# A change to a kernel

A Trainium2 kernel in raw Bass. Each change is traced through the code before it is run; then its result is given, and at the end why.

## The inputs

From the reference program:

~~~python
D_MODEL = 1024
BATCH = 1
SEQ = 128
DEPTH = 1
DEC_BATCH = 1
DEC_SEQ = 1024
PAST_LEN = 128
GRID_W = 64
D_MIX = D_MODEL
D_POOL = D_MIX // 2
POOL_WINDOWS = (2, 4, 8, 16)
POOL_GROUP = D_POOL // len(POOL_WINDOWS)
D_SSM = D_MIX - D_POOL
SSM_P = 16
SSM_G = D_SSM // SSM_P
SSM_N = 64
D_FF = 4 * D_MODEL
EPS = 1e-6
kernel_name = "hybrid_pool_s5_dit_prefix_step"
F32 = jnp.float32
_drawn_inputs = setup_inputs
def setup_inputs(seed: int = 0) -> dict:
    key = jax.random.key(seed)
    ks = iter(jax.random.split(key, 40))
    def nrm(shape, scale):
        return jax.random.normal(next(ks), shape, F32) * scale
    n_idx = jnp.arange(SSM_N, dtype=F32)
    return {
        "x_prompt": nrm((BATCH, SEQ, D_MODEL), 1.0),
        "x_sample": nrm((DEC_BATCH, DEC_SEQ, D_MODEL), 1.0),
        "state_ssm": nrm((DEC_BATCH, DEPTH, 2, SSM_G, SSM_N, 2), 0.3),
        "c": nrm((DEC_BATCH, D_MODEL), 1.0),
        "c_ctx": nrm((D_MODEL,), 1.0),
        "norm_mix": 1.0 + nrm((DEPTH, D_MODEL), 0.02),
        "norm_mlp": 1.0 + nrm((DEPTH, D_MODEL), 0.02),
        "w_ada": nrm((DEPTH, D_MODEL, 6 * D_MODEL), 0.5 * D_MODEL ** -0.5),
        "b_ada": nrm((DEPTH, 6 * D_MODEL), 0.02),
        "w_in": nrm((DEPTH, D_MODEL, D_MIX), D_MODEL ** -0.5),
        "w_out": nrm((DEPTH, D_MIX, D_MODEL), D_MIX ** -0.5),
        "pool_w": nrm((DEPTH, len(POOL_WINDOWS), POOL_GROUP, POOL_GROUP), POOL_GROUP ** -0.5),
        "pool_scale": 1.0 + nrm((DEPTH, D_POOL), 0.1),
        "ssm_a_re": -0.5 + nrm((DEPTH, 2, SSM_G, SSM_N), 0.01),
        "ssm_a_im": math.pi * n_idx + nrm((DEPTH, 2, SSM_G, SSM_N), 0.01),
        "ssm_log_dt": jax.random.uniform(next(ks), (DEPTH, 2, SSM_G), F32,
                                         math.log(1e-3), math.log(1e-1)),
        "ssm_b_re": nrm((DEPTH, 2, SSM_G, SSM_N, SSM_P), (0.5 / SSM_P) ** 0.5),
        "ssm_b_im": nrm((DEPTH, 2, SSM_G, SSM_N, SSM_P), (0.5 / SSM_P) ** 0.5),
        "ssm_c_re": nrm((DEPTH, 2, SSM_G, SSM_P, SSM_N), (0.5 / SSM_N) ** 0.5),
        "ssm_c_im": nrm((DEPTH, 2, SSM_G, SSM_P, SSM_N), (0.5 / SSM_N) ** 0.5),
        "ssm_d": nrm((DEPTH, SSM_G, SSM_P), 1.0),
        "ssm_w_glu": nrm((DEPTH, D_SSM, D_SSM), D_SSM ** -0.5),
        "w_mlp1": nrm((DEPTH, D_MODEL, D_FF), D_MODEL ** -0.5),
        "w_mlp2": nrm((DEPTH, D_FF, D_MODEL), D_FF ** -0.5),
        "norm_out": 1.0 + nrm((D_MODEL,), 0.02),
    }
def setup_inputs(seed=0):
    import zlib
    import numpy as np
    out = dict(_drawn_inputs(seed))
    spreads = {}
    factors = {'state_ssm': 4.738,
     'norm_mix': 3.119,
     'norm_mlp': 6.582,
     'pool_scale': 2.874,
     'ssm_a_re': 4.353,
     'ssm_c_re': 5.579,
     'ssm_c_im': 5.411,
     'norm_out': 2.856}
    for name, (base, spread) in spreads.items():
        noise = np.random.default_rng([zlib.crc32(name.encode()), seed]).standard_normal(out[name].shape)
        drawn = base * np.exp(spread * noise) if base else spread * noise
        out[name] = __import__('jax').numpy.asarray(drawn.astype(out[name].dtype))
    for name, factor in factors.items():
        out[name] = (out[name] * factor).astype(out[name].dtype)
    return out
~~~

## The kernel

This version passes the check below. Parts that the changes do not touch are left out, as marked.

~~~python
import concourse.bass as bass
from concourse import mybir
F32 = mybir.dt.float32
F32R = mybir.dt.float32r
ALU = mybir.AluOpType
ACT = mybir.ActivationFunctionType
P = 128
D = 1024
KB = D // P
LAT, CTX = 1024, 128
T = LAT + CTX
TT = T // P
TG = 384
# ... lines 14 to 16 left out
CH = CL + CC
NR, NK = 16, CH // 16
KL = CL // 16
G, N, SP = 32, 64, 16
Q = 2 * G
# ... lines 22 to 28 left out
PITCH = GW + 8
PADDED = 31 * PITCH + 8
FLAT_CTX = ROWS * PITCH + 8
FLAT = FLAT_CTX + CTX + 8
GB = G // 2
# ... lines 34 to 45 left out
KBYTE = 1024
RESERVED = 16 * KBYTE + 128
def build(nc, x_prompt, x_sample, state_ssm, vectors, w_ada, b_ada, w_in, w_out, pool_w, ssm_a_re, ssm_a_im, ssm_log_dt, ssm_b_re, ssm_b_im, ssm_c_re, ssm_c_im, ssm_d,
          ssm_w_glu, w_mlp1, w_mlp2, norm_out, inv_count, y_prompt, y_sample, new_state):
    V, S, PE, GP = nc.vector, nc.scalar, nc.tensor, nc.gpsimd
    def at(name, shape, offset, dt=F32):
        return nc.alloc_sbuf_tensor_at(name, list(shape), dt, offset=offset)
    R_X, R_W, R_RAW, R_A, R_U, R_P, R_S, R_C = (RESERVED + k * 512 for k in (0, 144, 208, 240, 304, 340, 376, 395))
    XH = at("x_hi", [P, KB, T], R_X, F32R)
    XL = at("x_lo", [P, KB, T], R_X + 36 * KBYTE, F32R)
# ... lines 56 to 61 stand in the diff
    HT0 = [at(f"h_tile{i}", [P, KB, P], o) for i, o in enumerate((R_S, R_P, R_P + 10 * KBYTE))]
    BIAS0 = at("ada_bias0", [1, 2048], R_P)
    ROW0 = [at("ada_row0", [2, 512], R_P + 8 * KBYTE), at("ada_row1", [2, 512], R_X)]
    BX = at("b_re_im", [P, Q, SP], R_P + 10 * KBYTE)
    BY = at("b_im_re", [P, Q, SP], R_P + 14 * KBYTE)
# ... lines 67 to 83 left out
    B1 = at("b_bar", [P, Q, SP], R_C)
    PR = at("pow_re", [P, L + 1, Q], R_C + 4096)
    PI = at("pow_im", [P, L + 1, Q], R_C + 6400)
    ID = at("identity", [P, P], R_C + 8704)
    AQ = at("a8_im_signed", [P, Q], R_C + 9216)
    ADA = [at(f"ada_cols{i}", [P, 2, KB], R_C + 9728 + 64 * i) for i in range(4)]
    COL = at("vector_cols", [P, 36], R_C + 9984)
    CONST = at("constants", [P, 4], R_C + 10144)
    EPSB, CSG, ONE = CONST[:, 0:1], CONST[:, 1:2], CONST[0:1, 2:4]
# ... lines 93 to 95 left out
    PROJ = [at(f"proj{i}", [P, L, CH], R_U + 9216 + i * 4608) for i in range(2)]
    WB = [at("to_state_a", [P, 2, GB, P], R_A), at("to_state_b", [P, 2, GB, P], R_W + 16 * KBYTE)]
    U = [at(f"u_chunks{i}", [P, GB, CH], R_U + i * 9216) for i in range(2)]
# ... lines 99 to 105 stand in the diff
    KK = [[t_[:, 0:8], t_[:, 8:16]] for t_ in (KKA, KKB)]
    Y = [at(f"y_chunks{i}", [P, GB, CH], R_U + i * 9216) for i in range(2)]
    C1 = at("c_signed", [P, Q, SP], R_A + 6 * KBYTE)
    C2 = at("c_turned", [P, Q, SP], R_A + 10 * KBYTE)
    TPQ = at("fold_pq", [P, 1152], R_S)
# ... lines 111 to 118 stand in the diff
    POOL = at("pool_in", [P, 4, T], R_A + 14336)
    PB = [at(f"sums{i}", [P, PADDED], R_X + 8960 * i) for i in range(2)]
    RZ = at("column_sums", [P, PADDED], R_X + 36 * KBYTE)
    PAD0 = at("padded", [P, FLAT], R_X + 36 * KBYTE + 8960)
    CTXB = at("ctx_sums", [P, CTX], R_X + 36 * KBYTE + 14144)
    PWS = at("pool_w_sb", [P, 4, P], R_X + 36 * KBYTE + 15872)
    INV = at("inv_count_b", [P, T], R_S + 4608)
    ACC = at("acc", [P, TT, D], R_U)
    YR = at("y_rows", [P, 4, T], R_U)
    YH = at("y_hi", [P, 4, TG], R_A, F32R)
    YL = at("y_lo", [P, 4, TG], R_A + 6 * KBYTE, F32R)
# ... lines 130 to 132 left out
    GBT = at("gate_b", [P, 2, D], R_C)
# ... lines 134 to 137 left out
    FH = at("f_hi", [P, 2, T], R_A, F32R)
    FL = at("f_lo", [P, 2, T], R_A + 9 * KBYTE, F32R)
# ... lines 140 to 148 left out
    BANK = [nc.alloc_psum_tensor(f"bank{i}", [P, 512], F32) for i in range(8)]
# ... lines 150 to 152 left out
    GD = scratch("gates", (2, 2, D))
    names = ["raw0", "raw1", "raw2", "raw3", "ada_used", "w_hi", "w_split", "mm_act", "mm_dve", "ev_act",
             "ev_dve", "vec_in", "dtab_in", "b_in", "bias0_in", "xt0", "xt1", "xt2", "xt3", "xt4", "xt5", "xt6", "xt7", "xt8", "id_ready", "id_zero", "sgn_ready",
             "dve", "powers", "chain", "silu_done", "ada_mm", "row_ready", "ada_cols",
             "tab_dt", "tab_e", "tab_th", "tab_sin", "sq", "root", "xn", "tr", "aff_d", "aff_a", "h_hi", "h_lo",
             "st_in", "in_mm", "in_ev", "in_part", "ud_w0", "ud_w1", "ud_w2", "ud_w3", "u_in0", "u_in1", "u_in2", "u_in3", "u_gp0", "u_gp1", "u_gp2", "u_gp3",
             "wbt", "wbt_mm", "wb_ready", "st_mm", "st_part", "st_act", "st_even", "pair_mm", "rot", "rows", "down_mm", "st_dve", "cs_in", "c_ready", "dd_in", "dd_ready",
             "pad_zero", "rz_zero", "pad_act", "pad_read", "inv_in", "inv_read", "pooled", "pw_in", "map_mm", "map_ev",
             "ca_ready", "kk_mm", "kk_ready", "loc_in0", "loc_in1", "filled", "cx_h", "y_mm", "y_ev", "yd_w0", "yd_w1", "yd_w2", "yd_g0", "yd_g1", "yk0", "yk1", "yk2", "yr0", "yr1", "yr2",
             "row2", "cols2", "gates_w", "acts", "part_ev", "gated", "xt_in0", "xt_in1", "xc_in", "root_inv", "gb_in", "y_split_hi", "y_split", "so", "so_hi",
# ... lines 163 to 168 stand in the diff
    u_gp = [[s.u_gp0, s.u_gp1], [s.u_gp2, s.u_gp3]]
    loc_in = [s.loc_in0, s.loc_in1]
# ... lines 171 to 174 left out
    N_ADA0, N_IN, N_ADA2, N_HALF, N_GLU = 16, 8, 2 * (KB + 1), 4, 2
    FIRST_IN = N_ADA0
# ... lines 177 to 180 left out
    FIRST_MLP = FIRST_OUT1 + N_HALF
    W_GLU, W_OUT2, W_OUT1, W1 = N_IN, N_IN + N_GLU, N_IN + N_GLU + N_HALF, N_IN + N_GLU + 2 * N_HALF
# ... lines 183 to 190 stand in the diff
        if w < W_OUT2:
            return GLUW[w - W_GLU]
# ... lines 193 to 196 left out
    ada_v = w_ada[0].rearrange("(k p) n -> p k n", p=P)
# ... lines 198 to 209 left out
    def turn_banks(t):
        return (BANK[4], BANK[5]) if t % 2 == 0 else (BANK[6], BANK[7])
# ... lines 212 to 235 left out
    def in_order(ap):
        return ap.rearrange("p (k r j) -> p k r j", r=NR, j=L)
    def u_dst(b, h, j):
        return U[b][j * SP:(j + 1) * SP, 8 * h:8 * h + 8, :]
    def u_src(b, h, j):
        i = 2 * b + h
        return UD[i * P:(i + 1) * P, j * CH:(j + 1) * CH].rearrange("(g p) t -> p g t", p=SP)
# ... lines 243 to 248 left out
        return BANK[4 + n % 4] if n < 8 else BANK[5 + (n - 8) % 3]
    @block.sync
# ... lines 251 to 260 stand in the diff
                sp.wait_ge(s.ada_used, N_ADA0 + m - FIRST_ADA2 + 1)
            else:
                sp.wait_ge(s.w_split, W_GLU + m - FIRST_GLU + 1)
        def load(n, dst, src):
# ... lines 265 to 271 stand in the diff
            if k < KB:
                load_ada(n, part, k)
            else:
                load(n, RAW[n % 4][0:1, :], b_ada[:, part * D:(part + 1) * D])
        def load_in(i):
            n = FIRST_IN + i
            load(n, RAW[n % 4][:].rearrange("p (k f) -> p k f", k=KB), in_v[:, :, IN_MB[i] * P:(IN_MB[i] + 1) * P])
        def load_u(b, h):
            sp.wait_ge(uds[2 * b + h], 16)
            for j in range(0, L, 2):
                sp.dma_start(u_dst(b, h, j), u_src(b, h, j)).then_inc(u_in[b][h], 16)
        sp.dma_start(COL[:], vectors[:]).then_inc(s.vec_in, 16)
        for i in range(N_ADA0):
            load_ada(i, PARTS[i // KB], i % KB)
# ... lines 286 to 299 left out
        def store_y(b, h):
            sp.wait_ge(s.y_ev, 2 * (8 * b + 4 * (h + 1)))
# ... lines 302 to 306 left out
        def load_y(ks, g):
            q = (s.yr0, s.yr1, s.yr2)[g]
            for k in ks:
                dst = YR[:, k, :]
                if g < 2:
                    sp.dma_start(lat_j3(dst[:, g * TG:(g + 1) * TG]), yds[:, k, 3 * g:3 * g + 3, 0:CL]).then_inc(q, 16)
                else:
                    sp.dma_start(lat_j3(dst[:, 2 * TG:LAT]), yds[:, k, 6:8, 0:CL]).then_inc(q, 16)
                    sp.dma_start(dst[:, LAT:T].rearrange("p (j c) -> p j c", c=CC), yds[:, k, :, CL:CH]).then_inc(q, 16)
# ... lines 316 to 322 left out
        sp.wait_ge(yd_w[0], 16 * 2 * L)
        sp.wait_ge(s.y_mm, 8)
# ... lines 325 to 328 left out
        sp.wait_ge(yd_w[2], 16 * L // 2)
        sp.wait_ge(yd_g[1], 16 * L // 2)
        sp.wait_ge(s.y_mm, 16)
# ... lines 332 to 335 left out
        sp.wait_ge(s.fin_ready, 1)
        sp.dma_start(new_state[0, 0].rearrange("d g n r -> (d g) (n r)"), STO[:].rearrange("q n r -> q (n r)")).then_inc(s.fin_out, 16)
        for i in range(N_HALF):
            load_rows(FIRST_OUT1, 0, i)
        def load_mlp(i, f0, col):
# ... lines 341 to 345 left out
            sp.dma_start(dst, src).then_inc(raw_in[n % 4], 16)
        for i in range(4):
            sp.wait_ge(s.w_split, W1 + i - 4 + 1)
            load_mlp(i, slice((i - 2) * P, (i - 1) * P) if i >= 2 else None, slice(0, FC))
        sp.wait_ge(s.acc, 14)
        sp.dma_start(XT[0][:], x_prompt[:]).then_inc(s.xc_in, 16)
        with sp.Fori(1, NFC) as ch:
            for i in range(4):
                sp.wait_ge(s.w_split, ch * 4 + (W1 + i - 4 + 1))
                load_mlp(i, bass.ds(ch * FC + (i - 2) * P, P) if i >= 2 else None, bass.ds(ch * FC, FC))
        for n, t in enumerate(FINAL_ORDER):
            sp.wait_ge(s.y_final, n + 1)
            if t < L:
                sp.dma_start(ys_v[:, t, :], ACC[:, t, :]).then_inc(s.out_w, 16)
            else:
                sp.dma_start(y_prompt[:], ACC[:, t, :]).then_inc(s.out_w, 16)
        sp.wait_ge(s.out_w, 16 * TT)
        sp.wait_ge(s.fin_out, 16)
    @block.gpsimd
    def _(gp):
        GP.memset(ID[:], 0.0).then_inc(s.id_zero, 1)
        gp.wait_ge(s.id_zero, 1)
        GP.affine_select(out=ID[:], in_=ID[:], compare_op=ALU.not_equal, fill=1.0, base=0, pattern=[[-1, P]],
                         channel_multiplier=1).then_inc(s.id_ready, 1)
        gp.wait_ge(s.id_ready, 1)
        GP.memset(SGN[0:N, :], -1.0).then_inc(s.sgn_ready, 1)
        gp.wait_ge(s.sgn_ready, 1)
        GP.memset(SGN[N:P, :], 1.0).then_inc(s.sgn_ready, 1)
        gp.wait_ge(s.sgn_ready, 2)
        GP.memset(ONE[:], 1.0).then_inc(s.sgn_ready, 1)
        for t in range(TT):
            if t:
                gp.wait_ge(s.ada_used, t)
            if t < L:
                gp.dma_start(XS[t][:], xs_v[:, t, :]).then_inc(x_in[t], 16)
            else:
                gp.dma_start(XS[t][:], x_prompt[:]).then_inc(x_in[t], 16)
        def power_chain():
# ... lines 384 to 392 left out
            for i in range(6):
# ... lines 394 to 398 left out
                next_(GP.tensor_tensor(dr, dr, di, ALU.subtract))
                next_(GP.tensor_tensor(di, sr, si, ALU.mult))
                next_(GP.tensor_scalar(di, di, 2.0, None, ALU.mult))
                sr, si = AR_[i][:], AI_[i][:]
            for p0, own, other in ((0, 0, 1), (N, 1, 0)):
                half = slice(p0, p0 + N)
                next_(GP.tensor_scalar(COEF[half, own, :], PR[half, L, :], 1.0, None, ALU.mult))
                next_(GP.tensor_scalar(COEF[half, other, :], AQ[half, :], 1.0, None, ALU.mult))
                next_(GP.tensor_scalar(ID2[half, :], ID[half, half], 1.0, None, ALU.mult))
# ... lines 408 to 410 left out
            for j in range(1, L, 2):
                gp.dma_start(u_dst(b, h, j), u_src(b, h, j)).then_inc(u_gp[b][h], 16)
# ... lines 413 to 418 stand in the diff
            GP.tensor_tensor(DD[:], DD[:], ID[0:SP, 0:SP].unsqueeze(1).to_broadcast([SP, G, SP]), ALU.mult).then_inc(s.dd_ready, 1)
        gp.wait_ge(s.st_mm, 16)
# ... lines 421 to 426 left out
        def turn_local(b, h):
            gp.wait_ge(s.kk_ready, 8 * b + 4 * (h + 1))
            gp.wait_ge(s.down_mm, 8)
            kv = KK[b][h].rearrange("p g e c -> p g (e c)")
            for j in range(L):
                gp.dma_start(LOC[b][j * SP:(j + 1) * SP, 8 * h:8 * h + 8, :], kv[:, :, (L - 1 - j) * SP:(L - 1 - j) * SP + P])\
# ... lines 433 to 437 left out
            gp.dma_start(INV[:], inv_count[gi].partition_broadcast(P)).then_inc(s.inv_in, 16)
        for b in range(2):
# ... lines 440 to 453 stand in the diff
                load_counts(1)
            gp.wait_ge(s.y_ev, 2 * (8 + 4 * (h + 1)))
            g0 = GB + 8 * h
            for j in range(1, L, 2):
                gp.dma_start(yd[:, g0:g0 + 8, j * CH:(j + 1) * CH], Y[1][j * SP:(j + 1) * SP, 8 * h:8 * h + 8, :])\
# ... lines 459 to 472 left out
        for t in range(TT):
# ... lines 474 to 477 left out
            for n in range(2):
                gp.wait_ge(s.gated, 2 * t + n + 1)
                half = slice(n * 512, n * 512 + 512)
                GP.tensor_tensor(ACC[:, t, half], ACC[:, t, half], XT[t % 2][:, half], ALU.add).then_inc(s.acc, 1)
# ... lines 482 to 487 left out
        with gp.Fori(0, NFC - 1) as ch:
            for i in range(18):
# ... lines 490 to 492 left out
                GP.tensor_tensor(a, a, BT[i % 4][:], ALU.add).then_inc(s.acc, 1)
    @block.scalar
    def _(act):
# ... lines 496 to 499 left out
        for k in range(2):
            part = PARTS[k]
            act.dma_start(BIAS0[:, k * D:(k + 1) * D], b_ada[:, part * D:(part + 1) * D]).then_inc(s.bias0_in, 16)
# ... lines 503 to 515 left out
        def stats(t, src, dump, base):
            S.activation(dump, src, ACT.Square, accum_out=STAT[0][:, t:t + 1]).then_inc(s.sq, 1)
            act.wait_ge(s.sq, base + t + 1)
            S.activation(STAT[1][:, t:t + 1], STAT[0][:, t:t + 1], ACT.Sqrt, bias=EPSB[:], scale=1.0 / D).then_inc(s.root, 1)
        def affine(t, ht, ada, base):
            cond = 0 if t < L else 1
            act.wait_ge(s.tr, base + t + 1)
            n = len(ht)
            if base + t >= n:
                act.wait_ge(s.h_lo, base + t - n + 1)
            for k in range(4, KB):
                S.activation(ht[t % len(ht)][:, k, :], turn_banks(t)[1][:, (k - 4) * P:(k - 3) * P], ACT.Identity,
                             scale=ADA[ada][:, cond, k:k + 1], bias=ADA[ada + 1][:, cond, k:k + 1]).then_inc(s.aff_a, 1)
        def round_hi(t, ht, base):
            act.wait_ge(s.aff_a, 4 * (base + t + 1))
            act.wait_ge(s.aff_d, 4 * (base + t + 1))
            S.activation(XH[:, :, t * P:(t + 1) * P], ht[t % len(ht)][:], ACT.Copy).then_inc(s.h_hi, 1)
        def split_hi(w, n):
            raw_landed(act, n)
            if w < N_IN:
                if w >= 2:
                    act.wait_ge(s.in_mm, IN_END[w - 2] + 1)
                elif w == 1:
                    act.wait_ge(s.tr, 4)
# ... lines 540 to 552 left out
            S.activation(w_split_bufs(w)[0][:], RAW[n % 4][:], ACT.Copy).then_inc(s.w_hi, 1)
        act.wait_ge(s.tabs, 2)
        def first_row(part, hf):
            n = 2 * part + hf
            act.wait_ge(s.ada_mm, part + 1)
            if n >= 2:
                act.wait_ge(s.ada_cols, n - 1)
            for i in range(2):
                j = 2 * hf + i
                S.activation(ROW0[hf][:, 256 * i:256 * i + 256], BANK[part][32 * j:32 * j + 2, 0:256], ACT.Copy).then_inc(s.row_ready, 1)
# ... lines 563 to 584 left out
        def project(a):
            i, g = IN_SEQ[a]
            act.wait_ge(s.in_mm, a + 1)
# ... lines 588 to 612 left out
        def states_out(i):
# ... lines 614 to 618 left out
            S.activation(H[b][:, q:q + 2, 1:NR, :], body, ACT.Copy).then_inc(s.st_part, 1)
            S.activation(E[b][:, q:q + 2, :], edge, ACT.Copy).then_inc(s.st_act, 1)
        def even_out(i):
# ... lines 622 to 625 left out
            S.activation(H[1][:, q:q + 2, 1:NR:2, :], src[:, :, 0:NR:2, :] if d == 0 else src[:, :, NR - 1::-2, :], ACT.Copy).then_inc(s.st_even, 1)
        def odd_out(i):
# ... lines 628 to 632 left out
            S.activation(H[1][:, q:q + 2, 2:NR:2, :], body, ACT.Copy).then_inc(s.st_part, 1)
# ... lines 634 to 656 left out
        def pad(gi):
            if gi == 0:
                act.wait_ge(s.pad_zero, 1)
# ... lines 660 to 666 left out
        def ada_row(part, hf):
# ... lines 668 to 670 left out
            act.wait_ge(s.ada_used, N_ADA0 + (KB + 1) * (part - 1))
            if part == 2:
                act.wait_ge(s.in_mm, 24)
# ... lines 674 to 680 left out
            if part in (2, 5):
                act.wait_ge(s.row2, 2 * (n + 1))
                act.dma_start(GD[0 if part == 2 else 1, :, hf * 512:hf * 512 + 512], row).then_inc(s.gates_w, 16)
        def ada_col(part, hf):
            act.wait_ge(s.cols2, 2 * (part - 3) + hf + 1)
            cols = BANK[4 + part % 2][:, 256 + 8 * hf:264 + 8 * hf].rearrange("p (k a) -> p a k", a=2)
            S.activation(ADA[3 if part == 3 else 2][:, :, 4 * hf:4 * hf + 4], cols, ACT.Copy).then_inc(s.acts, 1)
        def kernels_out(b, i):
            h, jj = i // 4, i % 4
# ... lines 690 to 692 left out
            S.activation(KK[b][h][:, jj:8:4].rearrange("p n e c -> p n (e c)"),
                         BANK[6 + h][32 * jj:32 * jj + SP, 0:480].rearrange("p (n f) -> p n f", n=2), ACT.Copy).then_inc(s.kk_ready, 1)
# ... lines 695 to 808 left out
        for t in range(1, TT + LAG + 1):
# ... lines 810 to 812 left out
            if u < TT:
                act.wait_ge(s.acc, 2 * (u + 1))
                if u >= 2:
                    act.wait_ge(s.tr, TT + u - 1)
# ... lines 817 to 819 left out
            if u < TT:
                act.wait_ge(s.root_inv, u + 1)
                S.activation(XN[u % 2][:], ACC[:, u, :], ACT.Copy, scale=STAT[2][:, u:u + 1]).then_inc(s.xn, 1)
            if t > LAG:
                round_hi(t - LAG - 1, HT1, TT)
# ... lines 825 to 831 stand in the diff
                act.wait_ge(s.mm_act, ch * 6 + (A_STRAIGHT + 6))
            S.activation(w_split_bufs(w)[0][:], RAW[n % 4][:], ACT.Copy).then_inc(s.w_hi, 1)
# ... lines 834 to 845 left out
        def act_final_chunk():
# ... lines 847 to 853 left out
            for i in range(2):
                act.wait_ge(s.mm_act, ch * 6 + (A_STRAIGHT + 6))
                S.activation(w_split_bufs(W1 + i)[0][:], RAW[(FIRST_MLP + 2 + i) % 4][:], ACT.Copy).then_inc(s.w_hi, 1)
# ... lines 857 to 859 left out
        for n, t in enumerate(FINAL_ORDER):
# ... lines 861 to 865 left out
            S.activation(STAT[1][:, t:t + 1], STAT[0][:, t:t + 1], ACT.Sqrt, bias=EPSB[:], scale=1.0 / D).then_inc(s.root, 1)
    @block.vector
    def _(dve):
# ... lines 869 to 908 left out
        def to_state(n, tmp, ops=(0, 1, 2)):
# ... lines 910 to 912 left out
            out = WB[b][:, d, 8 * h:8 * h + 8, :].rearrange("n g (j p) -> n g j p", p=SP)
            powers = [t_[:, L - 1::-1, q0:q0 + 8] if d == 0 else t_[:, 0:L, q0:q0 + 8] for t_ in (PR, PI)]
            pr, pi = (t_.rearrange("n e q -> n q e").unsqueeze(3).to_broadcast([P, 8, L, SP]) for t_ in powers)
            b1, b2 = (t_[:, q0:q0 + 8, :].unsqueeze(2).to_broadcast([P, 8, L, SP]) for t_ in (B1, BY))
            tmp = tmp[:, 0:8 * P].rearrange("n (g j p) -> n g j p", g=8, p=SP)
# ... lines 918 to 923 left out
            if 2 in ops:
                dve.wait_ge(s.dve, count[0])
                tt(out, out, tmp, ALU.add).then_inc(s.wbt, 1)
# ... lines 927 to 933 stand in the diff
            tmp = TPQ[:, 0:8 * P].rearrange("n (g j p) -> n g j p", g=8, p=SP)
            tt(tmp, c2, pi, ALU.mult).then_inc(s.dve, 1)
            tt(out, c1, pr, ALU.mult).then_inc(s.dve, 1)
            count[0] += 2
            dve.wait_ge(s.dve, count[0])
            tt(out, out, tmp, ALU.add).then_inc(s.ca_ready, 1)
            dve.wait_ge(s.ca_ready, 4 * b + 2 * d + h + 1)
        def normed(t, src, dst, base):
            dve.wait_ge(s.root, base + t + 1)
            then(V.reciprocal(STAT[2][:, t:t + 1], STAT[1][:, t:t + 1]))
            ts(dst, src, STAT[2][:, t:t + 1], None, ALU.mult).then_inc(s.xn, 1)
        def affine(t, ht, ada, base):
            cond = 0 if t < L else 1
            dve.wait_ge(s.tr, base + t + 1)
            n = len(ht)
            if base + t >= n:
                dve.wait_ge(s.h_lo, base + t - n + 1)
            for k in range(4):
                ts(ht[t % len(ht)][:, k, :], turn_banks(t)[0][:, k * P:(k + 1) * P], ADA[ada][:, cond, k:k + 1],
                   ADA[ada + 1][:, cond, k:k + 1], ALU.mult, ALU.add).then_inc(s.aff_d, 1)
        def round_lo(t, ht, base):
            dve.wait_ge(s.h_hi, base + t + 1)
            tt(XL[:, :, t * P:(t + 1) * P], ht[t % len(ht)][:], XH[:, :, t * P:(t + 1) * P].bitcast(F32), ALU.subtract).then_inc(s.h_lo, 1)
        def split_lo(w, n):
            dve.wait_ge(s.w_hi, w + 1)
            hi, lo = w_split_bufs(w)
            tt(lo[:], RAW[n % 4][:], hi[:].bitcast(F32), ALU.subtract).then_inc(s.w_split, 1)
# ... lines 961 to 1086 left out
        def turn(b, h, d):
            q0 = d * G + b * GB + 8 * h
# ... lines 1089 to 1092 left out
        def add_down(b, u):
            q0 = u // 2 % 2 * GB + 8 * (u // 4) + 4 * (u % 2)
            dve.wait_ge(s.down_mm, 8 * b + u + 1)
            dst = H[b][:, q0:q0 + 4, 1:NR:2, :]
            tt(dst, dst, down_bank(b, u)[:, 0:2 * CH].rearrange("p (q r k) -> p q r k", q=4, k=NK), ALU.add).then_inc(s.filled, 1)
        def pool_window(gi):
# ... lines 1099 to 1105 stand in the diff
            for st in range(gi + 1):
                back, ahead = halves(st)
                ext = w // 2 - (1 << st)
# ... lines 1109 to 1111 left out
                else:
                    lo, hi = 8, 8 + (ROWS - 1) * PITCH + GW
                    o = 8 * PITCH
                    then(tt(RZ[:, lo + o:hi + o], src[:, lo - back:hi - back], src[:, lo + ahead:hi + ahead], ALU.add))
# ... lines 1116 to 1159 left out
                w = 4 + SPLIT_AT.index(k)
                split_lo(w, FIRST_IN + w)
# ... lines 1162 to 1167 stand in the diff
            for h in range(2):
                for d in range(2):
                    turn(b, h, d)
# ... lines 1171 to 1177 stand in the diff
                            add_down(0, u)
        scan(1, lambda k: None)
# ... lines 1180 to 1249 left out
        def lo_loop(ch, i, ahead):
# ... lines 1251 to 1253 left out
            tt(lo[:], RAW[n % 4][:], hi[:].bitcast(F32), ALU.subtract).then_inc(s.w_split, 1)
# ... lines 1255 to 1281 left out
        def final_chunk():
            ch = NFC - 1
            dve.wait_ge(s.acc, ADDED + ch * 18)
# ... lines 1285 to 1291 stand in the diff
                    hi, lo = w_split_bufs(W1 + i - 1)
                    dve.wait_ge(s.w_hi, ch * 4 + (W1 + i))
                    tt(lo[:], W2G[i - 3][:], hi[:].bitcast(F32), ALU.subtract).then_inc(s.w_split, 1)
            for i in range(18):
# ... lines 1296 to 1304 left out
                if i in (1, 2):
                    hi, lo = w_split_bufs(W1 + i - 1)
                    dve.wait_ge(s.w_hi, ch * 4 + (W1 + 4 + i))
                    tt(lo[:], RAW[(FIRST_MLP + 1 + i) % 4][:], hi[:].bitcast(F32), ALU.subtract).then_inc(s.w_split, 1)
# ... lines 1309 to 1321 left out
    def _(pe):
        mm = PE.matmul
        def three(out, stat, mov, first, last):
            (sh_, sl), (mh, ml) = stat, mov
            mm(out, sh_, mh, start=first, stop=False)
            mm(out, sh_, ml, start=False, stop=False)
            return mm(out, sl, mh, start=False, stop=last)
        def ada_unit(part, k):
            n = part * KB + k
# ... lines 1331 to 1337 stand in the diff
            pe.wait_ge(s.row_ready, 2 * (n + 1))
# ... lines 1339 to 1344 stand in the diff
                ada_unit(part, k)
                if part == 1 and k == KB - 2:
# ... lines 1347 to 1352 stand in the diff
                last = mm(BANK[part][32 * j:32 * j + 2, 0:256], ONE[:], BIAS0[:, part * D + 256 * j:part * D + 256 * j + 256],
                          start=False, stop=True, skip_group_check=True)
# ... lines 1355 to 1368 stand in the diff
                if g == 0:
                    pe.wait_ge(s.w_split, i + 1)
# ... lines 1371 to 1376 left out
            wh = WH[i % 2][:].rearrange("p (k f) -> p k f", k=KB)
            wl = WL[i % 2][:].rearrange("p (k f) -> p k f", k=KB)
            for k in range(k0, k1):
                last = three(BANK[a % 4][:, 0:TG], (wh[:, k], wl[:, k]),
                             (XH[:, k, g * TG:(g + 1) * TG], XL[:, k, g * TG:(g + 1) * TG]), k == 0, k == KB - 1)
            if k1 == KB:
                last.then_inc(s.in_mm, 1)
# ... lines 1384 to 1390 stand in the diff
            b, d, i = k // 8, k // 4 % 2, k % 4
            n = WB_ORDER.index(k)
            pe.wait_ge(s.wbt, TABLES.index((b, d, i // 2)) + 1)
            if k == 0:
                pe.wait_ge(s.aff_a, 4 * TT)
                pe.wait_ge(s.aff_d, 4 * TT)
# ... lines 1397 to 1402 left out
            for q in range(4):
                last = PE.transpose(wb_bank(k)[:, q * P:(q + 1) * P], WB[b][:, d, 4 * i + q, :], ID[:])
            last.then_inc(s.wbt_mm, 1)
        def states(i):
# ... lines 1407 to 1417 left out
            for n in range(2):
                last = mm(bank[:, n * CH:(n + 1) * CH], WB[b][:, d, g0 + n, :], U[b][:, g0 + n, :], start=(n == 0 or b == 0), stop=(b == 0),
                          skip_group_check=True)
            last.then_inc(s.st_mm, 1)
        def pair_sums(i):
# ... lines 1423 to 1426 left out
            for n in range(2):
                src = H[1][:, d * GB + g0 + n, :, :]
                o, src = (out[:, n, 1:NR:2, :], src[:, 1:NR:2, :]) if d == 0 else (out[:, n, 0:NR:2, :], src[:, NR - 1::-2, :])
                last = mm(o, ROT[1][d][:, g0 + n, :], src, start=False, stop=True, skip_group_check=True)
            last.then_inc(s.pair_mm, 1)
        def down(b, u):
# ... lines 1433 to 1440 left out
            for n in range(4):
                last = mm(down_bank(b, u)[:, n * NK * 8:(n + 1) * NK * 8], ROT[b][d][:, g0 + n, :],
                          H[b][:, d * GB + g0 + n, 0:NR:2, :], start=True, stop=True)
            last.then_inc(s.down_mm, 1)
        def ada_unit2(u):
            part, k = 2 + u // (KB + 1), u % (KB + 1)
# ... lines 1447 to 1455 left out
            cv = COL[:, 0:16].rearrange("p (a k) -> p a k", a=2)[:, :, k % KB]
            for j in range(4):
                o = BANK[4 + part % 2][32 * j:32 * j + 2, 0:256]
                if k < KB:
                    last = mm(o, cv, RAW[n % 4][:, 256 * j:256 * j + 256], start=(k == 0), stop=False, skip_group_check=True)
                else:
                    last = mm(o, ONE[:], RAW[n % 4][0:1, 256 * j:256 * j + 256], start=False, stop=True, skip_group_check=True)
            last.then_inc(s.ada_used, 1)
# ... lines 1464 to 1483 left out
        def ada_turn(part, hf):
            pe.wait_ge(s.row2, 4 * (part - 2) + 2 * (hf + 1))
            for i in range(4):
                o = 256 + 8 * hf + 2 * i
                r0 = 0 if part < 4 else 32
                last = PE.transpose(BANK[4 + part % 2][:, o:o + 2], ROW2[0 if part < 4 else 1][:, i * P:(i + 1) * P],
                                    ID[r0:r0 + 2, r0:r0 + 2])
            last.then_inc(s.cols2, 1)
        def kernel_quad(b, u):
# ... lines 1493 to 1499 left out
                pe.wait_ge(s.kk_ready, 4 * (h + 1))
            quad = [(jj, 4 * u + jj, b * GB + 4 * u + jj) for jj in range(4)]
# ... lines 1502 to 1514 stand in the diff
                    g = b * GB + 8 * h + jj
                    last = mm(o, ID[0:SP, 0:SP], DD[:, g:g + 5:4, :], start=False, stop=True, skip_group_check=True)
                last.then_inc(s.kk_mm, 1)
        def y_pair(b, i):
# ... lines 1519 to 1523 left out
            for n in range(2):
                g = 2 * i + n
# ... lines 1526 to 1533 stand in the diff
            pe.wait_ge(loc_in[1], 16 * 2 * L)
            pe.wait_ge(s.y_ev, 2 * (8 + i - 3))
            for n in range(2):
                mm(BANK[i][:, n * CH:(n + 1) * CH], LOC[1][:, 2 * i + n, :], U[1][:, 2 * i + n, :], start=(n == 0), stop=False,
                   skip_group_check=True)
        def channel_map(i):
# ... lines 1540 to 1550 left out
            mm(out[:, 0:TG], PWS[:, gi, :], POOL[:, gi, g * TG:(g + 1) * TG], start=True, stop=True).then_inc(s.map_mm, 1)
# ... lines 1552 to 1579 left out
        PE.transpose(BANK[6][0:Q, 0:P], FIN[:], ID[:]).then_inc(s.fin_mm, 1)
        pe.wait_ge(s.pw_in, 16)
        for i in range(3):
            channel_map(i)
        def out_block(o_, w0):
# ... lines 1585 to 1591 left out
            for r in range(N_HALF):
                k, (wh, wl) = (4 if o_ < 18 else 0) + r, w_split_bufs(w0 + r)
                last = three(BANK[o_ % 4][:], (XH[:, k, t * P:(t + 1) * P], XL[:, k, t * P:(t + 1) * P]),
                             (wh[:, n * 512:n * 512 + 512], wl[:, n * 512:n * 512 + 512]), r == 0, r == N_HALF - 1)
            last.then_inc(s.mm_dve, 1)
        pe.wait_ge(s.w_split, W_GLU + N_GLU)
        def glu_part(g, ks, n_split):
            pe.wait_ge(s.y_split, n_split)
            yh, yl = y_split(g)
            for m in range(4):
# ... lines 1602 to 1606 left out
                for k in ks:
                    wh, wl = (v[:].rearrange("p (k f) -> p k f", k=2)[:, k % 2, m * P:(m + 1) * P] for v in w_split_bufs(W_GLU + k // 2))
                    last = three(glu_bank(g, m)[:, 0:TG], (wh, wl), (yh[:, k], yl[:, k]), k == 0, k == 3)
                if ks[-1] == 3:
                    last.then_inc(s.mm_act, 1)
# ... lines 1612 to 1616 left out
        def hidden(ch, outs):
            for i in outs:
# ... lines 1619 to 1624 left out
                for k in range(KB):
                    wh, wl = (v[:].rearrange("p (k f) -> p k f", k=4)[:, k % 4, m * P:(m + 1) * P] for v in w_split_bufs(W1 + k // 4))
                    last = three(BANK[i % 4][:, 0:TG], (wh, wl), (XH[:, k, g * TG:(g + 1) * TG], XL[:, k, g * TG:(g + 1) * TG]),
                                 k == 0, k == KB - 1)
                last.then_inc(s.mm_act, 1)
        def back(ch):
            pe.wait_ge(s.w_split, ch * 4 + (W1 + 4))
            for i in range(18):
# ... lines 1633 to 1638 left out
                for r in range(2):
                    wh, wl = w_split_bufs(W1 + 2 + r)
                    last = three(BANK[(6 + i) % 4][:], (FH[:, r, t * P:(t + 1) * P], FL[:, r, t * P:(t + 1) * P]),
                                 (wh[:, n * 512:n * 512 + 512], wl[:, n * 512:n * 512 + 512]), r == 0, r == 1)
                last.then_inc(s.mm_dve, 1)
        def back_final():
            ch = NFC - 1
            pe.wait_ge(s.w_split, ch * 4 + (W1 + 4))
            for i in range(18):
# ... lines 1648 to 1655 left out
                for r in range(2):
                    wh, wl = w_split_bufs(W1 + (2 if t < L else 0) + r)
                    last = three(BANK[(6 + i) % 4][:], (FH[:, r, t * P:(t + 1) * P], FL[:, r, t * P:(t + 1) * P]),
                                 (wh[:, n * 512:n * 512 + 512], wl[:, n * 512:n * 512 + 512]), r == 0, r == 1)
                last.then_inc(s.mm_dve, 1)
# ... lines 1661 to 1743 left out
~~~

## The check

Each version is built for the chip and then run in the instruction-level simulator with its race detector on. The run must end, and the outputs must be finite and agree with the reference within bounds. A version can fail by a data race, a semaphore race, a deadlock, NaN or inf, wrong values, a read of memory that it has not written, or a refusal by the build. The simulator fills memory that was never written with NaN and refuses most reads of bytes that still belong to an earlier tile.

## Change 1, to the kernel above

~~~diff
--- before.py
+++ after.py
@@ -56,6 +56,7 @@
     WH = [at(f"w_hi{i}", [P, 1024], R_W + i * 8 * KBYTE, F32R) for i in range(4)]
     WL = [at(f"w_lo{i}", [P, 1024], R_W + i * 8 * KBYTE + 4 * KBYTE, F32R) for i in range(4)]
     RAW = [at(f"raw{i}", [P, 1024], R_RAW + i * 4 * KBYTE) for i in range(4)]
+    FIRST_RAW = RAW + [at(f"first_raw{i}", [P, 1024], R_X + i * 4 * KBYTE) for i in range(1, 13)]
     XS = [at(f"x_tile{i}", [P, D], R_W + 4 * i * KBYTE if i < 6 else R_A + 4 * (i - 1) * KBYTE) for i in range(TT)]
     SQ0 = at("square_dump0", [P, D], R_A + 16 * KBYTE)
     TPB = at("table_tmp", [P, D], R_A + 16 * KBYTE)
@@ -99,7 +100,8 @@
     H = [at("states_a", [P, G, NR, NK], R_P), at("states_b", [P, G, NR, NK], R_X + 18 * KBYTE)]
     E = [at("block_sums_a", [P, G, NK], R_S + 7680), at("block_sums_b", [P, G, NK], R_X + 72448)]
     FIN = at("ctx_final", [P, Q], R_C + 9472)
-    CA = [at("from_state_a", [P, 2, GB, P], R_X), at("from_state_b", [P, 2, GB, P], R_W)]
+    CA = [[[at(f"from_state_{n}{d}{h}", [P, 8, P], R_A if o == R_X and d == h == 0 else o + 4 * KBYTE * (2 * d + h)) for h in range(2)]
+           for d in range(2)] for n, o in (("a", R_X), ("b", R_W))]
     LOC = [at("local_a", [P, GB, P], R_X + 36 * KBYTE), at("local_b", [P, GB, P], R_X + 54 * KBYTE)]
     KKA = at("kernels_a", [SP, GB, 15, SP], R_W + 16 * KBYTE)
     KKB = at("kernels_b", [SP, GB, 15, SP], R_W + 16 * KBYTE)
@@ -111,8 +113,8 @@
     TP, TQ = at("fold_p", [P, 576], R_S), at("fold_q", [P, 576], R_S + 2304)
     AR_, AI_ = ([at(f"a{8 << i}_{n}", [P, Q], R_S + 4608 + 512 * (i - 1) + 256 * k) for i in range(1, 7)]
                 for k, n in enumerate(("re", "im_signed")))
-    DD = at("d_diag", [SP, G, SP], R_A)
-    ROW2 = [at("ada_row2_0", [2, 512], R_X + 16 * KBYTE)[0:2, :], at("ada_row2_1", [34, 512], R_A + 2048)[32:34, :]]
+    DD = at("d_diag", [SP, G, SP], R_X)
+    ROW2 = [at("ada_row2_0", [2, 512], R_X + 16 * KBYTE)[0:2, :], at("ada_row2_1", [34, 512], R_X + 2048)[32:34, :]]
     COEF = at("turn_coef", [P, 2, Q], R_S + 8832)
     ID2 = at("half_identity", [P, N], R_S + 9344)
     ROT = [[at(f"turn_{n}{d}", [P, GB, P], R_X + (o + 18 * d) * KBYTE) for d in range(2)] for n, o in (("a", 36), ("b", 44))]
@@ -163,6 +165,7 @@
              "mix_hi", "mix_pool", "mix_ready", "acc", "f_ready", "fin_mm", "fin_ready", "fin_out", "no_in",
              "w2_gated", "gated_ctx", "y_final", "out_w", "tabs", "ada0", "sqr"]
     sem = {n: nc.alloc_semaphore(n) for n in names}
+    first_in = [nc.alloc_semaphore(f"first_raw{i}_in") for i in range(12)]
     s = type("Sems", (), sem)
     x_in = [s.xt0, s.xt1, s.xt2, s.xt3, s.xt4, s.xt5, s.xt6, s.xt7, s.xt8]
     u_in = [[s.u_in0, s.u_in1], [s.u_in2, s.u_in3]]
@@ -183,8 +186,13 @@
     raw_in = [s.raw0, s.raw1, s.raw2, s.raw3]
     PARTS = [1, 0, 2, 3, 4, 5]
     IN_MB = [4, 5, 6, 7, 0, 1, 2, 3]
+    def landings(n):
+        return 1 if n < 4 else n // 4 - 2
     def raw_landed(eng, n):
-        eng.wait_ge(raw_in[n % 4], 16 * (n // 4 + 1))
+        if 4 <= n < 16:
+            eng.wait_ge(first_in[n - 4], 16)
+        else:
+            eng.wait_ge(raw_in[n % 4], 16 * landings(n))
     def w_split_bufs(w):
         if w < N_IN:
             return WH[w % 2], WL[w % 2]
@@ -251,10 +259,10 @@
     def _(sp):
         def free(n):
             m = n - 4
-            if m < 0:
+            if n < N_ADA0:
                 return
             if m < FIRST_IN:
-                sp.wait_ge(s.ada_used, m + 1)
+                sp.wait_ge(s.ada_used, n - N_ADA0 + 1)
             elif m < FIRST_ADA2:
                 sp.wait_ge(s.w_split, m - FIRST_IN + 1)
             elif m < FIRST_GLU:
@@ -265,7 +273,10 @@
             free(n)
             sp.dma_start(dst, src).then_inc(raw_in[n % 4], 16)
         def load_ada(n, part, k):
-            load(n, RAW[n % 4][:], ada_v[:, k, part * D:(part + 1) * D])
+            if 4 <= n < N_ADA0:
+                sp.dma_start(FIRST_RAW[n][:], ada_v[:, k, part * D:(part + 1) * D]).then_inc(first_in[n - 4], 16)
+            else:
+                load(n, RAW[n % 4][:], ada_v[:, k, part * D:(part + 1) * D])
         def load_ada_unit(u):
             n = FIRST_ADA2 + u
             part, k = 2 + u // (KB + 1), u % (KB + 1)
@@ -413,6 +424,7 @@
         for h in range(2):
             load_u(0, h)
         def skip_weights():
+            gp.wait_ge(s.in_mm, 24)
             gp.wait_ge(s.cx_h, 1)
             gp.dma_start(DD[:].rearrange("p g c -> p (g c)"), ssm_d[0].rearrange("g p -> (g p)").partition_broadcast(SP)).then_inc(s.dd_in, 16)
             gp.wait_ge(s.dd_in, 16)
@@ -440,14 +452,15 @@
             for h in range(2):
                 turn_local(b, h)
         gp.wait_ge(s.loc_in1, 16 * 2 * L)
-        gp.wait_ge(s.down_mm, 16)
-        GP.memset(PAD0[:], 0.0).then_inc(s.pad_zero, 1)
-        gp.dma_start(PWS[:], pool_w[0].rearrange("i c d -> c i d")).then_inc(s.pw_in, 16)
         gp.wait_ge(s.y_mm, 8)
-        GP.memset(RZ[:], 0.0).then_inc(s.rz_zero, 1)
+        GP.memset(RZ[:, 0:2048], 0.0).then_inc(s.rz_zero, 1)
         gp.wait_ge(s.filled, 9)
         gp.wait_ge(s.kk_ready, 16)
         load_counts(0)
+        gp.wait_ge(s.down_mm, 16)
+        GP.memset(PAD0[:], 0.0).then_inc(s.pad_zero, 1)
+        GP.memset(RZ[:, 2048:PADDED], 0.0).then_inc(s.rz_zero, 1)
+        gp.dma_start(PWS[:], pool_w[0].rearrange("i c d -> c i d")).then_inc(s.pw_in, 16)
         yd = YD.rearrange("(g p) t -> p g t", p=SP)
         for h in range(2):
             if h:
@@ -825,7 +838,7 @@
         act.wait_ge(s.h_lo, 2 * TT)
         def w_hi_loop(ch, i, ahead):
             w, n = W1 + i + 4 * ahead, FIRST_MLP + i + 4 * ahead
-            act.wait_ge(raw_in[n % 4], ch * 16 + 16 * (n // 4 + 1))
+            act.wait_ge(raw_in[n % 4], ch * 16 + 16 * landings(n))
             if i >= 2:
                 act.wait_ge(s.mm_dve, ch * 18 + B_STRAIGHT)
             else:
@@ -927,7 +940,7 @@
                 dve.wait_ge(s.wbt, n + 1)
         def from_state(b, d, h):
             q0 = d * G + b * GB + 8 * h
-            out = CA[b][:, d, 8 * h:8 * h + 8, :].rearrange("n g (j p) -> n g j p", p=SP)
+            out = CA[b][d][h][:].rearrange("n g (j p) -> n g j p", p=SP)
             powers = [t_[:, 1:L + 1, q0:q0 + 8] if d == 0 else t_[:, L:0:-1, q0:q0 + 8] for t_ in (PR, PI)]
             pr, pi = (t_.rearrange("n e q -> n q e").unsqueeze(3).to_broadcast([P, 8, L, SP]) for t_ in powers)
             c1, c2 = (t_[:, q0:q0 + 8, :].unsqueeze(2).to_broadcast([P, 8, L, SP]) for t_ in (C1, C2))
@@ -1099,7 +1112,7 @@
             w = 2 << gi
             dve.wait_ge(s.pad_act, 2 * (gi + 1))
             if gi == 0:
-                dve.wait_ge(s.rz_zero, 1)
+                dve.wait_ge(s.rz_zero, 2)
                 dve.wait_ge(s.y_mm, 8)
                 dve.wait_ge(s.acts, 2)
             src = PAD0
@@ -1162,6 +1175,7 @@
         dve.wait_ge(s.chain, 32)
         scan(0, beside_first)
         dve.wait_ge(s.c_ready, 2)
+        from_state(0, 0, 0)
         dve.wait_ge(s.in_mm, 24)
         dve.wait_ge(s.chain, 38)
         for b in (1, 0):
@@ -1171,7 +1185,8 @@
         for b in range(2):
             for d in range(2):
                 for h in range(2):
-                    from_state(b, d, h)
+                    if (b, d, h) != (0, 0, 0):
+                        from_state(b, d, h)
                     k = 4 * b + 2 * d + h
                     if k in (3, 4):
                         for u in range(4 * (k - 3), 4 * (k - 2)):
@@ -1285,7 +1300,7 @@
             for i in range(6):
                 if i in (0, 1):
                     n = FIRST_MLP + 2 + i
-                    dve.wait_ge(raw_in[n % 4], ch * 16 + 16 * (n // 4 + 1))
+                    dve.wait_ge(raw_in[n % 4], ch * 16 + 16 * landings(n))
                     tt(W2G[i][:], RAW[n % 4][:], GBT[:, 0, :], ALU.mult).then_inc(s.w2_gated, 1)
                 square(ch, i)
                 if i in (3, 4):
@@ -1331,7 +1346,7 @@
             raw_landed(pe, n)
             cv = COL[:, 0:16].rearrange("p (a k) -> p a k", a=2)[:, :, k]
             for j in range(4):
-                last = mm(BANK[part][32 * j:32 * j + 2, 0:256], cv, RAW[n % 4][:, 256 * j:256 * j + 256], start=(k == 0), stop=False,
+                last = mm(BANK[part][32 * j:32 * j + 2, 0:256], cv, FIRST_RAW[n][:, 256 * j:256 * j + 256], start=(k == 0), stop=False,
                           skip_group_check=True)
             last.then_inc(s.ada_used, 1)
         def first_turn(n):
@@ -1339,6 +1354,14 @@
             for i in range(4):
                 last = PE.transpose(BANK[6 + n // 2][:, 64 + 8 * n + 2 * i:66 + 8 * n + 2 * i], ROW0[n % 2][:, i * P:(i + 1) * P], ID[0:2, 0:2])
             last.then_inc(s.ada_cols, 1)
+        def turn_tile(t, src, base):
+            pe.wait_ge(s.xn, base + t + 1)
+            if t >= 2:
+                pe.wait_ge(s.aff_d, 4 * (base + t - 1))
+                pe.wait_ge(s.aff_a, 4 * (base + t - 1))
+            for k in range(KB):
+                last = PE.transpose(turn_banks(t)[k // 4][:, (k % 4) * P:(k % 4 + 1) * P], src[:, k * P:(k + 1) * P], ID[:])
+            last.then_inc(s.tr, 1)
         pe.wait_ge(s.silu_done, 1)
         for part in range(2):
             for k in range(KB):
@@ -1347,6 +1370,7 @@
                     pe.wait_ge(s.id_ready, 1)
                     for n in range(2):
                         first_turn(n)
+                    turn_tile(0, XS[0], 0)
             pe.wait_ge(s.bias0_in, 32)
             pe.wait_ge(s.sgn_ready, 3)
             for j in range(4):
@@ -1355,14 +1379,6 @@
             last.then_inc(s.ada_mm, 1)
         for n in range(2, 4):
             first_turn(n)
-        def turn_tile(t, src, base):
-            pe.wait_ge(s.xn, base + t + 1)
-            if t >= 2:
-                pe.wait_ge(s.aff_d, 4 * (base + t - 1))
-                pe.wait_ge(s.aff_a, 4 * (base + t - 1))
-            for k in range(KB):
-                last = PE.transpose(turn_banks(t)[k // 4][:, (k % 4) * P:(k % 4 + 1) * P], src[:, k * P:(k + 1) * P], ID[:])
-            last.then_inc(s.tr, 1)
         def project(a, k0, k1):
             i, g = IN_SEQ[a]
             if k0 == 0:
@@ -1384,7 +1400,8 @@
         for t in range(TT):
             if t == 1:
                 pe.wait_ge(s.ada0, 2)
-            turn_tile(t, XS[t], 0)
+            if t:
+                turn_tile(t, XS[t], 0)
             if t in BESIDE:
                 project(*BESIDE[t])
         def turn_wb(k):
@@ -1502,13 +1519,13 @@
             def out(jj, lo, hi):
                 return BANK[6 + h][32 * jj:32 * jj + SP, n * 240 + lo:n * 240 + hi]
             for jj, gl, g in quad:
-                mm(out(jj, 0, 112), B1[:, G + g, :], CA[b][:, 1, gl, SP:P], start=(n == 0), stop=False, skip_group_check=True)
+                mm(out(jj, 0, 112), B1[:, G + g, :], CA[b][1][gl // 8][:, gl % 8, SP:P], start=(n == 0), stop=False, skip_group_check=True)
             for jj, gl, g in quad:
                 mm(out(jj, 112, 128), B1[:, G + g, :], C1[:, G + g, :], start=False, stop=False, skip_group_check=True)
             for jj, gl, g in quad:
                 mm(out(jj, 112, 128), B1[:, g, :], C1[:, g, :], start=False, stop=False, skip_group_check=True)
             for jj, gl, g in quad:
-                mm(out(jj, 128, 240), B1[:, g, :], CA[b][:, 0, gl, 0:112], start=False, stop=True, skip_group_check=True)
+                mm(out(jj, 128, 240), B1[:, g, :], CA[b][0][gl // 8][:, gl % 8, 0:112], start=False, stop=True, skip_group_check=True)
             if n == 1:
                 for jj in range(4):
                     o = BANK[6 + h][32 * jj:32 * jj + SP, 0:480].rearrange("p (n f) -> p n f", n=2)[:, :, 112:128]
@@ -1526,8 +1543,8 @@
                 o = BANK[i % 4][:, n * CH:(n + 1) * CH]
                 if not (b and i < 4):
                     mm(o, LOC[b][:, g, :], U[b][:, g, :], start=True, stop=False, skip_group_check=True)
-                mm(o, CA[b][:, 0, g, :], H[b][:, g, :, :], start=False, stop=False, skip_group_check=True)
-                last = mm(o, CA[b][:, 1, g, :], H[b][:, GB + g, NR - 1::-1, :], start=False, stop=True,
+                mm(o, CA[b][0][g // 8][:, g % 8, :], H[b][:, g, :, :], start=False, stop=False, skip_group_check=True)
+                last = mm(o, CA[b][1][g // 8][:, g % 8, :], H[b][:, GB + g, NR - 1::-1, :], start=False, stop=True,
                           skip_group_check=True)
             last.then_inc(s.y_mm, 1)
         def local_pair(i):
~~~

### Trace

**Step 1. Hunks in order.**
- `FIRST_RAW`: the four RAW tiles plus twelve 4 KiB tiles at R_X + 4 KiB to R_X + 52 KiB.
- `CA`: sixteen-group halves become separate [P, 8, P] tiles. The (a,0,0) tile goes to R_A; the others keep their old addresses.
- `DD` moves from R_A to R_X, and `ROW2[1]` from R_A + 2048 to R_X + 2048.
- `first_in`: twelve new semaphores.
- `landings`, `raw_landed`: new counts.
- `free`, `load_ada`: units 4 to 15 load without a wait.
- `skip_weights` gains a wait on `in_mm` 24.
- gpsimd: the RZ memset is split and the PAD0 memset and PWS load move later.
- `w_hi_loop`, `final_chunk`: new counts.
- `from_state(0, 0, 0)` runs before the `in_mm` wait, and its `out` is re-indexed.
- `pool_window` waits for `rz_zero` 2.
- PE: `FIRST_RAW[n]` is read, `turn_tile(0)` moves before unit 15, and CA is re-indexed.

**Step 2. Raw counts.** RAW[0] receives n=0, then n=16, 20 and so on. `landings(0)` = 1, `landings(16)` = 2, `landings(20)` = 3, and n=19 gives 2 on raw3. Each equals the number of loads issued on that semaphore. Can n=16 raise raw0 before the first landing is complete? `free(16)` waits for `ada_used` 1, and unit 0 had itself waited for raw0 at 16. n=19 waits for `ada_used` 4, the reader of RAW[3]. At n=20, m=16 takes the `w_split` 1 branch, the reader of n=16. Each of units 4 to 15 has its own semaphore and one DMA of 16, so no wait can be met by another load. The visible loop waits, `ch * 16 + 16 * landings(n)`, shift by the same two.

**Step 3. Bytes of FIRST_RAW.** R_X runs 72 KiB. n=4 sits at 4 to 8 KiB and n=15 at 48 to 52 KiB. `ROW0[1]` takes 0 to 2 KiB of R_X, below them. XH and XL cover the region; XL first receives `round_lo(0)`, which waits for `h_hi` 1, and XH first receives `round_hi(0)`. That waits for `aff_a` and `aff_d`, whose operands `ADA[0]` and `ADA[1]` need both parts. Those columns follow `ada_mm` 2, hence every read of FIRST_RAW. The order is a chain of semaphores. Lines 67 to 83, which place further early tables, are left out.

**Step 4. Early transposition.** After unit 14, PE waits for `row_ready` 2 and 4, runs `first_turn(0)` and `(1)`, then waits for `xn` 1. Does `xn` 1 depend on unit 15? The x load of tile 0 has no `ada_used` wait. `stats(0)` and `normed(0)` have no such wait in their bodies. Their place on ACT and DVE against `first_row(1, ...)` is left out; if either stood behind `ada_mm` 2, PE would hang. Nothing printed puts it there. Banks: `turn_banks(0)` is 4 and 5, the bias row accumulates in BANK[1], and the columns land in 6 and 7. No bank is shared, so has_written bits of the open group in BANK[1] survive. `id_ready` is awaited just before. The loop later skips t=0, so `tr` still counts one per tile.

**Step 5. from_state(0, 0, 0) into R_A.** It writes R_A to R_A + 4 KiB, which is `WB[0]` d=0, groups 0 to 7. Have the state matmuls finished reading it? C1 and C2 also lie within WB[0], at 6 to 14 KiB. The gpsimd stream waits for `st_mm` 16 before the left-out C lines, and DVE waits for `c_ready` 2 before the call. Sixteen `st_mm` increments at two groups each cover both directions of b=0. That the C preparation hangs on this wait is not printed, but its own destination needs the same reads done.
The tmp tile TPQ is R_S to R_S + 4096; AR_ starts at R_S + 4608, so the gpsimd chain is not touched. Within `from_state` the add waits for `dve` and then `ca_ready` 1. The later loop skips (0,0,0), and its next call waits for `ca_ready` 2. No increment is repeated.

**Step 6. Who else meets R_A 0 to 4 KiB?** DD and ROW2[1] were there and have left. POOL starts at 14336. YH covers 0 to 6 KiB, but it is made from YR, whose loads follow `y_mm` 8, when all b=0 readers of CA[0] are done.

**Step 7. DD in R_X.** It takes 0 to 2 KiB, over XH. The new `gp.wait_ge(s.in_mm, 24)` orders it after the last of 8 × 3 projections. CA (a,0,1) begins at 4 KiB, so there is no overlap. The next writer is PB[0]. DVE waits for `pad_act`, which follows `pad_zero`, and on gpsimd that now follows `kk_ready` 16. All DD reads are finished.

**Step 8. ROW2[1] in R_X.** It takes 2 to 4 KiB on partitions 32 and 33. It is written for parts 4 and 5, and part 2 on ACT has already waited for `in_mm` 24, so XH is dead. Does PB[0], at R_X to R_X + 8960, overwrite it while in use? `pool_window(0)` waits for `acts` 2, which covers part 3 only. Parts 4 and 5, and the gate DMA of part 5, would need to be finished before the first PB[0] write. ACT program order up to `pad(0)` may give part of this, but lines 695 to 808 are left out, as are PE 1552 to 1579. This place stays open; it is the one real suspicion.

**Step 9. RZ split.** PADDED = 31 × 72 + 8 = 2240, or 8960 bytes. The first 2048 columns are exactly 36 to 44 KiB of R_X, the place of LOC[0] and ROT[0][0], dead at `y_mm` 8. The rest, 44 to 44.75 KiB, and PAD0 lie in ROT[1][0], read by `down`; `down_mm` 16 now precedes both. The PWS load stays behind the same wait. DVE asks for two increments, which are both made. The gpsimd waits `y_mm` 8, `filled` 9, `kk_ready` 16 and `down_mm` 16 do not depend on PAD0 or RZ, so no cycle is seen.

**Step 10. Indices.** g=15 gives tile 1, index 7; g=8 gives tile 1, index 0. `SP:P` and `0:112` keep 112 columns. CA b addresses are 4 KiB × (2d + h), identical to the old layout. The named semaphores plus twelve stay under the 256 on the core, of which some are reserved, by a rough count of the printed names. The Trainium skill page on DMA warns that completion needs the full 16, and every new wait on a `first_in` semaphore asks for 16.

**Step 11. Weighing.** No printed line gives a failure. Ranked risks are ROW2[1] under PB[0], a race if part 5 runs late, then the unseen position of `normed(0)`, a hang. The riskiest access that closes is CA (a,0,0) over WB[0], by `dve.wait_ge(s.c_ready, 2)`. The matching waits added for DD and RZ fit the moves exactly. The forecast is a pass, with a data race as the alternative.

Verdict before the run: it passes the check (chance of passing: 69 in 100).

### Result

The version failed with a data race.

~~~text
RaceCondition: Single-core race (core 0)
WRITE(sums0_186) without proper synchronization with prior op READ(ada_row2_1_178) that updates gates_w to 64, but this WRITE only waited on gates_w >= 48. The prior op is SDMA packets on HWDGE queue of Activation (qActDynamicHW) engines 0,1 (#19 on engine 0).
Prior Instruction I-1408 : ACT DMACopy wait:S[row2]>=16 out=[dt.float32@gates_set+2560:[[1024, 2], [1, 512]]] in=[dt.float32@ada_row2_1_178_set+16384:[[512, 2], [1, 512]]] queue=qActDynamicHW mode=Copy oob_is_err=True cce_op=AluOpType.bypass single_packet=False ant_dge_precooked=True  update:S[gates_w]+=16
Current Instruction I-2641 : DVE TensorTensor wait:S[pad_read]>=1 out=[dt.float32@sums0_186_set+584:[[2240, 128], [72, 16], [1, 64]]] in=[dt.float32@column_sums_188_set+512:[[2240, 128], [72, 16], [1, 64]], dt.float32@column_sums_188_set+584:[[2240, 128], [72, 16], [1, 64]]] op=AluOpType.add  update:S[dve]++1
~~~

## Trying a fix

Step 8 found this: `ROW2[1]` at R_X + 2048 lies under `PB[0]`. The message's sums0 write knows `gates_w` 48; the fourth gate DMA, part 5's second half, brings 64. A repair owes that write a wait for 64, since `acts` 2 covers only part 3.

~~~diff
--- before.py
+++ after.py
@@ -1114,4 +1114,5 @@
             if gi == 0:
                 dve.wait_ge(s.rz_zero, 2)
+                dve.wait_ge(s.gates_w, 64)
                 dve.wait_ge(s.y_mm, 8)
                 dve.wait_ge(s.acts, 2)
~~~

Parts 2 and 5 make four gate DMAs of 16, so 64 means that every read of the row has ended before `PB[0]` is written. The new risk is a deadlock, if the last gate DMA stood behind the pooling. The count of 48 already known to the write likely comes from the wait before that last row on ACT, which puts its DMA ahead of `pad(0)`. A later race that this one hid remains possible. Chance of passing: 85 in 100.

The patched version passed the check.

The run confirms that the wait closes the race and causes no deadlock; the patched version was not run on a chip. It cures the fault, keeping the new address but giving up overlap of the last gate DMA with `pool_window(0)`, whose first sum, into `RZ`, does not touch the row. "every read of the row has ended": 64 counts only the gate DMAs; part 4's transposes rest on left-out order, as does the guess about ACT.

## Why change 1 failed

The Trainium skill's page on DMA gives the deciding rule: of a DMA's own increment only the full count shows that it has finished, and after that count a compute engine may overwrite its source. None of the waits printed in `pool_window(0)` counts the gate stores. Before the change the address protected the row: `R_A + 2048` shares no bytes with `PB`.

On a chip the gate row could be overwritten before it is read. That is a real hazard; how often it would strike is not run.

The trace in hindsight. Step 8 reached the place, then softened it with "ACT program order up to `pad(0)` may give part of this" and left it open. Issue order on ACT cannot finish a DMA's read. The store counts only on `gates_w`; `pad_act` is another semaphore.

Comparing the old address with the new one would have sharpened it: the move created a new reader and writer pair and added no wait for it.

Step 11 then wrote "No printed line gives a failure". It ranked ROW2[1] first among the risks and noted the waits added for DD and RZ, but not that no such wait is printed for ROW2[1], and still forecast a pass.

Step 2 miscounted one number: it says that the loop waits "shift by the same two", but `n // 4 + 1` became `n // 4 - 2`, a shift of three landings, one for each of the three loads that left each raw semaphore. The counts in the code are right, so this did not affect the result. The byte counts of steps 7 and 9 hold on recount.

To carry over. When a buffer that is the source of a DMA moves under another buffer's bytes, find the next writer there and, where it is a compute instruction, require that it be ordered after that DMA's completion, as by the full count on that DMA's own completion semaphore, directly or through a semaphore whose increment follows a wait for that count; engine issue order alone does not count.
